# A change to a kernel

A Trainium2 kernel in raw Bass. Each change is traced through the code before it is run; then its result is given, and at the end why.

## The inputs

From the reference program:

~~~python
D_MODEL = 1024
BATCH = 1
SEQ = 512
DEPTH = 1
HEAD_DIM = 64
Q_BLOCK = 128
A_HEADS = 4
A_PATTERNS = ((128, 1), (512, 4), (2048, 16))
A_GROUPS = 3
A_WIDTH = A_HEADS * HEAD_DIM
B_HEADS = 4
B_WIDTH = B_HEADS * HEAD_DIM
IDX_HEADS = 4
IDX_DIM = 64
TOPK_MAX = 256
C_HEADS = 4
C_WIDTH = C_HEADS * HEAD_DIM
C_LORA_W = 32
C_LORA_A = 32
C_LORA_G = 64
C_LORA_V = 16
C_IN = 3 * C_WIDTH + C_LORA_W + C_LORA_A + C_LORA_G
C_GN_EPS = 64e-5
D_HEADS = 4
D_INNER = D_HEADS * HEAD_DIM
D_GROUPS = 2
D_STATE = 64
D_CONV = 4
D_CHUNK = 128
D_XBC = D_INNER + 2 * D_GROUPS * D_STATE
D_NORM_EPS = 1e-5
N_BRANCH = 4
BRANCH_WIDTH = 256
N_EXPERT_GROUPS = 4
EXPERTS_PER_GROUP = 8
N_EXPERTS = N_EXPERT_GROUPS * EXPERTS_PER_GROUP
TOP_K_EXPERTS = 2
D_EXPERT = 512
MOE_BLOCK = 128
LN_EPS = 1e-5
DEEPNORM_ALPHA = (2 * DEPTH) ** 0.25
DEEPNORM_BETA = (8 * DEPTH) ** -0.25
IN_WIDTH = sum(size for _, size in IN_SEGMENTS)
_first_inputs = first_inputs
_narrow_inputs = first_inputs
def setup_inputs(seed=0):
    out = dict(first_inputs(seed))
    for name, value in second_inputs(seed + 1).items():
        if name != "x":
            out[name + "_2"] = value
    return out
def setup_inputs(seed=0):
    import zlib
    import numpy as np
    out = dict(_drawn_inputs(seed))
    spreads = {}
    factors = {'ctx_2': 8.0,
     'c_ctx_2': 5.579,
     'b_ada_2': 8.0,
     'g_attn_2': 8.0,
     'w_in_2': 3.884,
     'g_qa_2': 8.0,
     'w_uq_2': 8.0,
     'g_kva_2': 8.0,
     'w_ukv_2': 6.491,
     'g_mla_q_2': 8.0,
     'g_mla_k_2': 8.0,
     'g_na_q_2': 8.0,
     'g_na_k_2': 8.0,
     'rpb_2': 8.0,
     'w_mla_o_2': 6.539,
     'w_na_o_2': 4.628,
     'w_out_2': 3.965,
     'g_mlp_2': 6.758}
    for name, (base, spread) in spreads.items():
        noise = np.random.default_rng([zlib.crc32(name.encode()), seed]).standard_normal(out[name].shape)
        drawn = base * np.exp(spread * noise) if base else spread * noise
        out[name] = jnp.asarray(drawn.astype(out[name].dtype))
    for name, factor in factors.items():
        out[name] = (out[name] * factor).astype(out[name].dtype)
    return out
~~~

## The kernel

This version passes the check below. Parts that the changes do not touch are left out, as marked.

~~~python
from contextlib import ExitStack
import concourse.bass as bass
from concourse import mybir
F32 = mybir.dt.float32
I32 = mybir.dt.int32
U32 = mybir.dt.uint32
ALU = mybir.AluOpType
ACT = mybir.ActivationFunctionType
AX = mybir.AxisListType.X
P = 128
BANK = 512
BANKS = 8
T = 512
TT = T // P
D = 1024
DK = D // P
HD = 64
RING = 4
DEEP = 5
MERGED = 3
TILE = DK * BANK
# ... lines 22 to 32 left out
C_W = 256
# ... lines 34 to 37 left out
OFF_GATES = OFF_DT + 4
# ... lines 39 to 51 left out
    def __init__(self, pe, evac, on, tile=None, after=(), needs=(), other=None, pool="", reads=(), dma=False):
        self.dma, self.awaited = dma, None
        self.pe, self.evac, self.on, self.tile, self.other = pe, evac, on, tile, other
        self.after, self.needs, self.pool, self.reads = tuple(after), tuple(needs), pool, tuple(reads)
class Entry:
    def __init__(self, head, parts, n, turns, masks=None):
        self.head, self.parts, self.n, self.turns, self.masks = head, parts, n, turns, masks
class Quad:
    def __init__(self, steps, weigh, out, width):
        self.steps, self.weigh, self.out, self.width = steps, weigh, out, width
# ... lines 62 to 79 left out
        self.eng, self.sem, self.n = eng, sem, 0
# ... lines 81 to 84 left out
    def post(self, ins):
        self.n += 1
        ins.then_inc(self.sem, 1)
# ... lines 88 to 92 left out
        self.sig = Signals(self.nc, self.name)
        return self
    def sb(self, name, shape, dt=F32):
        return self.ctx.enter_context(self.nc.sbuf_tensor(f"{self.name}_{name}", shape, dt))
# ... lines 97 to 103 left out
        self.tiles, self.groups_done = tiles, groups_done
# ... lines 105 to 119 left out
        _, k, n = self.tiles[i]
# ... lines 121 to 138 left out
def group(pe, evac, on, tile=None, after=(), needs=(), other=None, pool="", reads=(), dma=False):
    return Group(pe, evac, on, tile, after, needs, other, pool, reads, dma)
# ... lines 141 to 150 left out
def products(M, name, groups, tiles=0, pools=ALL_BANKS, extra=None):
    nc, W = M.nc, M.weights
    sig, base = Signals(nc, name), M.groups
# ... lines 154 to 156 left out
    made = []
# ... lines 158 to 178 left out
        for on in "vsg":
# ... lines 180 to 185 left out
    with nc.Block() as block:
# ... lines 187 to 206 left out
        def mover(eng, on):
# ... lines 208 to 221 left out
            for g in groups:
                if g.dma and g.on == on and g.awaited is None:
# ... lines 224 to 237 left out
def move(eng, out, in_, scale=None):
    if on_scalar(eng):
        return eng.activation(out, in_, ACT.Copy, scale=1.0 if scale is None else scale)
# ... lines 241 to 245 left out
        last = pe.matmul(out, lhsT, rhs, start=(j == 0), stop=(j == len(pairs) - 1))
    return last
def column_groups(M, tile, c0, width, xT, out, on="v", scale=None, rows=T, evac=None, needs=()):
# ... lines 249 to 253 left out
        def pe(pe_, bank, r0=r0, n=n):
            return matmuls(pe_, bank[0:width, 0:n],
                           [(w[:, j, c0:c0 + width], xT[:, j, r0:r0 + n]) for j in range(k)])
        def ev(eng, bank, link, r0=r0, n=n):
            if evac:
                return evac(eng, bank[0:width, 0:n], link, r0, n)
            return move(eng, out[:, r0:r0 + n], bank[0:width, 0:n], scale)
        groups.append(group(pe, ev, on, tile, needs=needs))
    return groups
def row_groups(M, tile, c0, width, xT, outs, on="vs", rows=T, evac=None, needs=()):
# ... lines 264 to 267 left out
        def pe(pe_, bank, t=t):
            return matmuls(pe_, bank[:, 0:width],
                           [(xT[:, j, t * P:(t + 1) * P], w[:, j, c0:c0 + width]) for j in range(k)])
        def ev(eng, bank, link, t=t):
            if evac:
                return evac(eng, bank[:, 0:width], link, t)
            return move(eng, outs(t), bank[:, 0:width])
        groups.append(group(pe, ev, on[t % len(on)], tile, needs=needs))
    return groups
def transposes(M, src, dst, rows, cols, on="vs", evac=None, needs=None):
# ... lines 278 to 285 left out
            def ev(eng, bank, link, j=j, t0=t0, n=n):
                if evac:
                    return evac(eng, bank[:, 0:n * P], link, j, t0, n)
                return move(eng, dst(j, t0, n), bank[:, 0:n * P])
# ... lines 290 to 292 left out
def attend(M, st, name, quads, heads, nk, chunks, bufs=None, pool="scores"):
    slots = 3
    S, PT = bufs or (st.sb(f"{name}_S", [P, slots, heads, nk]), st.sb(f"{name}_PT", [P, 2, 2, chunks, 2 * P]))
# ... lines 296 to 299 left out
    steps = [(q, x, entries) for q, quad in enumerate(quads) for x, entries in enumerate(quad.steps)]
    N = len(steps)
    masked = steps[0][2][0].masks is not None
    scored, maxed, exped, normed, turned, weighed = {}, {}, {}, {}, {}, {}
# ... lines 304 to 340 left out
        def ev(dve, _, link):
            link(dve.reciprocal(scale[:, i % 4, :], total[:, i % 4, :]))
            for e, entry in enumerate(steps[i][2]):
                s = S[:, i % slots, e, 0:entry.n]
                last = dve.tensor_scalar(s, s, scale[:, i % 4, e:e + 1], None, ALU.mult)
            return last
        normed[i] = group(None, ev, "v", after=(exped[i],))
# ... lines 348 to 411 left out
def first_constants(M, st, pool):
    link = Chain(pool, st.sig["made"])
# ... lines 414 to 416 left out
        link(pool.affine_select(out=ap, in_=ap, compare_op=op, fill=fill_value, base=0, pattern=pattern,
                                channel_multiplier=1))
    fill(M.ident[:, :], 0.0)
    keep(M.ident[:, :], [[-1, P]], 1.0, ALU.not_equal)
    pool.sem_inc(st.sig["ident"], 1)
# ... lines 422 to 427 left out
    nc, link = M.nc, Chain(pool, sig["windows"])
    def keep(ap, pattern, base, cm, fill_value):
        link(pool.affine_select(out=ap, in_=ap, compare_op=ALU.is_ge, fill=fill_value, base=base,
                                pattern=pattern, channel_multiplier=cm))
# ... lines 432 to 451 left out
def load_x(M, st):
    sig, ada = st.sig, M.ada
# ... lines 454 to 464 left out
    first = gs[0].pe
    def first_pe(pe, bank):
        pe.wait_ge(sig["ident"], 1)
# ... lines 468 to 484 left out
def branch_a_in(M, qT, kT, v, extra):
# ... lines 486 to 490 left out
        dst, scale = (qT, HD ** -0.5) if lo < nq else (kT, None)
        def ev(eng, bank, link, r0, n, g=g, x=x, dst=dst, scale=scale):
            out = dst[:, x, :]
            if g:
                c = 4 if g == 1 else 16
                out, bank = class_order(out, g), bank.rearrange("p (i c) -> p i c", c=c)
            return move(eng, out, bank, scale)
        gs += column_groups(M, t0 + 3 * (lo // BANK), lo % BANK, P, M.xT, None, "vs"[(lo // P) % 2], evac=ev)
    for g in range(A_G):
        tile, c0 = t0 + 9 + 3 * (g // 2), (g % 2) * A_W
        w = M.weights.view(tile)
        for t in range(TT):
            def pe(pe_, bank, g=g, t=t, w=w, c0=c0):
                for j in range(DK):
                    left = class_tokens(M.xT[:, j, :], g, t)
# ... lines 506 to 515 left out
def branch_a_scores(M, st, qT, kT, S, band, block, stats):
    top = st.sb("top", [P, A_G, TT, A_H])
    gs, done = [], []
    for pair in range(2):
        for g, tiles in ((0, (0, 1)), (0, (2, 3)), (1, range(TT)), (2, range(TT))):
# ... lines 521 to 532 left out
            def masked(dve, bank, link, g=g, tiles=tiles, blocks=blocks, c0=c0, heads=heads):
# ... lines 534 to 554 left out
def branch_a_mix(M, st, stats, factor, done):
# ... lines 556 to 559 left out
    work = st.sb("work", [P, TT, A_H])
# ... lines 561 to 601 left out
    ready = []
# ... lines 603 to 609 left out
def branch_a_out(M, st, S, v, factor, ready, oT):
    PT = st.sb("PT", [P, 2, A_COLS])
# ... lines 612 to 614 left out
        def scale(dve, _, link, h=h):
# ... lines 616 to 624 left out
    for h in range(A_H):
        pair, side = h // 2, h % 2
# ... lines 627 to 639 left out
        def weigh(pe, bank, pair=pair):
# ... lines 641 to 646 left out
            for g, c0 in ((1, 7 * P), (2, 11 * P)):
                for t in range(TT):
                    for x in range(2):
                        h, half = 2 * pair + x, slice(x * HD, (x + 1) * HD)
                        right = PT[:, x, c0 + t * P:c0 + (t + 1) * P]
                        if g == 2:
                            right = right.rearrange("p (c i) -> p c i", c=4)
# ... lines 654 to 657 left out
        weighed.append(group(weigh, lambda eng, bank, link, pair=pair: move(eng, oT[:, pair, :], bank), "v",
                             needs=turns[h - 1] + turns[h]))
        gs += [scales[h - 1], scales[h], *turns[h - 1], *turns[h], weighed[-1]]
    return gs
def branch_b_in(M, qT, kT, v, iqT, ikT, iw):
# ... lines 663 to 671 left out
    def both(pe, bank):
        for j in range(DK):
            for half in (0, HD):
                last = pe.matmul(bank[half:half + HD, :], w[:, j, 0:HD], M.xT[:, j, :], start=j == 0, stop=j == DK - 1)
        return last
# ... lines 677 to 679 left out
def branch_b_index(M, st, iqT, ikT, iw, mask):
    relu = st.sb("relu", [P, 4, 9 * P])
    top = st.sb("top", [P, 8])
    first = group(None, lambda dve, _, link: dve.tensor_copy(mask[:, 0, 0:P], M.causal[:, :]), "v")
# ... lines 684 to 693 left out
            def add(dve, _, link, t=t, h=h, n=n, r0=r0):
                s, r = mask[:, t, 0:n], relu[:, h, r0:r0 + n]
                if h == 0:
                    return dve.tensor_scalar(s, r, iw[:, t, h:h + 1], None, ALU.mult)
                return dve.scalar_tensor_tensor(s, r, iw[:, t, h:h + 1], s, ALU.mult, ALU.add)
            adds.append(group(None, add, "v", after=(logits[-1], *adds)))
        def choose(dve, _, link, t=t, n=n):
# ... lines 701 to 709 left out
def branches_ab(M, oT_a, oT_b, big, c_in, c_extra):
    nc = M.nc
    with Stage(nc, "ab") as st:
# ... lines 713 to 717 left out
        S = big[:, 0:A_H * A_COLS].rearrange("p (h n) -> p h n", h=A_H)
        with Stage(nc, "a") as sa:
# ... lines 720 to 746 left out
            mix, ready = branch_a_mix(M, sa, stats, factor, done)
# ... lines 748 to 752 left out
        mask = st.sb("mask", [P, TT, T])
# ... lines 754 to 757 left out
        for pair in range(2):
            for t0 in range(0, TT, 2):
                steps = []
                for t in (t0, t0 + 1):
                    n, entries = (t + 1) * P, []
                    for h in (2 * pair, 2 * pair + 1):
                        half = slice((h % 2) * HD, (h % 2 + 1) * HD)
                        entries.append(Entry(h, [(0, b_qT[half, pair, t * P:n], b_kT[half, pair, 0:n], n)], n,
                                             [(s * P, P, 0, s) for s in range(t + 1)], [(0, n, mask[:, t, 0:n])]))
# ... lines 767 to 772 left out
        with Stage(nc, "b_att") as sb:
            products(M, "b_att", sum(attend(M, sb, "b", quads, 2, T, TT), []), pools=PAIRED_BANKS)
CH = 64
# ... lines 776 to 800 stand in the diff
        link(pool.memset(pair[0:HD, 0:1], 1.0))
        link(pool.memset(pair[HD:P, 1:2], 1.0))
    return masks
def gate_and_out(M, t0, n, xT, oT, merged, sg, tmp, used, halves, gate_fn=None):
# ... lines 805 to 844 left out
        done = upto
    return out
def branches(M, oT, merged):
# ... lines 848 to 856 stand in the diff
        cols = sf.sb("cols", [P, 5, 2])
        mu = sf.sb("mu", [P, 7])
        lora = sf.sb("lora", [P, C_W])
        pc = big[:, 0:7 * (T + 1)].rearrange("p (c n) -> p c n", c=7)
        def small(sp):
            s = sf.sig["small"]
            for j, n in enumerate(("c_w0", "c_a0", "c_kk", "c_ka", "c_rk")):
                sp.dma_start(cols[:, j, :], A[n]).then_inc(s, 16)
            sp.dma_start(mu[:, :], A["c_mu"]).then_inc(s, 16)
            sp.dma_start(lora[0:32, :], A["c_w2"][0]).then_inc(s, 16)
            sp.dma_start(lora[32:64, :], A["c_a2"][0]).then_inc(s, 16)
            sp.dma_start(lora[64:P, :], A["c_g2"][0]).then_inc(s, 16)
            sp.wait_ge(s, 9 * 16)
        def c_in():
            t0, gs = M.weights.taken, []
# ... lines 872 to 893 stand in the diff
    z = 6144
    mix, b_hat, k_hat, rk, decay = part(z, 7), *(part(z + 3584 + i * 1024, 2) for i in range(4))
    inv_T, inv, xT, xz = (squares(z + i * 2048) for i in range(4))
    u0, u, y = (work[:, z + 2048 + i * 1024:z + 3072 + i * 1024].rearrange("p (t n) -> p t n", t=TT) for i in range(3))
    state = work[:, z + 5120:z + 5632].rearrange("p (a h n) -> p a h n", a=2, h=4)
    faded = work[:, z + 5632:z + 5888].rearrange("p (h n) -> p h n", h=4)
    bonus = st.sb("bonus", [P, TT, 4])
    ends = st.sb("ends", [P, 2, NCH])
# ... lines 902 to 908 stand in the diff
        sp.dma_start(gw[:, :], row_bcast(A["c_gn_w"][0], C_W)).then_inc(sig["gains"], 16)
        sp.dma_start(gb[:, :], row_bcast(A["c_gn_b"][0], C_W)).then_inc(sig["gains"], 16)
        ssm.loads(sp)
    operands, ready = rwkv_operands(M, pc, mu, mix, steps, cols, lora, heads, pair, reset, r_hat, a_hat, b_hat, k_hat,
                                    rk, decay, ends, g_rows, bonus)
    v = mix[:, 4:6, :]
    rows = []
    for src, dst in ((b_hat, b_rows), (k_hat, k_rows), (v, v_rows)):
        rows += transposes(M, lambda c, t, src=src: src[:, c, t * P:(t + 1) * P],
                           lambda t, c0, n, dst=dst: dst[:, t, :], 2, TT, on="s", needs=[ready] * 2)
# ... lines 919 to 944 stand in the diff
    fill, used = [], []
    for n in range(2):
        fill += gate_and_out(M, t0 + 3 * n, n, M.xT, oT[n], merged, gates[0], gates[1], used, False)
    late = [[g] for g in ssm.projections(t0 + 6, inverted)]
    a, b = 9, 20
    gs = woven(operands, fill[:a]) + woven([rows[i:i + 2] for i in range(0, 12, 2)] + [outer], []) \
        + woven(inverse, fill[a:b]) + woven(scan, fill[b:] + late[:2]) + woven(output, late[2:]) + turned
    products(M, "c_p", gs, tiles=12, extra={"sync": loads, "gpsimd": ssm.constants, "late": ssm.landed})
def rwkv_operands(M, pc, mu, mix, steps, cols, lora, heads, pair, reset, r_hat, a_hat, b_hat, k_hat, rk, decay, ends,
# ... lines 954 to 980 left out
        def pe_gates(pe, bank, i=i):
# ... lines 982 to 986 left out
        gated.append(group(pe_gates, lambda act, bank, link, i=i: act.activation(
            g_rows[:, 2 * i:2 * i + 2, :].rearrange("p t n -> p (t n)"), bank, ACT.Copy), "s", needs=(lows,)))
# ... lines 989 to 1029 left out
    def hats(dve, _, link):
        link.post(dve.tensor_tensor(k_hat[:, :, :], k_hat[:, :, :], grow[:, :, :], ALU.mult))
        link.post(dve.tensor_tensor(r_hat, r, decay[:, :, :], ALU.mult))
        for c in range(2):
            link.post(dve.scalar_tensor_tensor(a_hat[:, c, :], kk[:, c, :], -1.0, prev[:, c, :], ALU.mult, ALU.mult))
        link.post(dve.tensor_copy(ends[:, :, :], decay[:, :, :].rearrange("p c (k n) -> p c k n", n=CH)[:, :, :, CH - 1]))
        last = dve.tensor_tensor(b_hat[:, :, :], a[:, :, :], grow[:, :, :], ALU.mult)
        dve.wait_ge(link.sem, link.n)
        return last
# ... lines 1039 to 1093 stand in the diff
    steps, states, lasts = [[cleared]], (cleared,), []
    for c in range(NCH):
        t, pb, par = c // 2, (c % 2) * CH, c % 2
        now = slice(c * CH, (c + 1) * CH)
        mine = state[:, par, :, :]
        def pe_u0(pe, bank, t=t, pb=pb, now=now, mine=mine):
# ... lines 1100 to 1113 stand in the diff
        def pe_y(pe, bank, t=t, pb=pb, now=now, mine=mine):
# ... lines 1115 to 1122 stand in the diff
        if c + 1 == NCH:
            steps += [[first], [second], [third]]
            lasts.append(third)
            break
        def fade(dve, _, link, par=par, c=c):
            for h in range(4):
                h0 = (h % 2) * HD
                last = dve.tensor_scalar(faded[h0:h0 + HD, h, :], state[h0:h0 + HD, par, h, :],
                                         ends[h0:h0 + HD, h // 2, c:c + 1], None, ALU.mult)
# ... lines 1132 to 1136 left out
        def pe_state(pe, bank, t=t, pb=pb):
            for h in range(4):
                out, two, one = bank[:, h * HD:(h + 1) * HD], slice((h // 2) * P, (h // 2 + 1) * P), slice(h * HD, (h + 1) * HD)
# ... lines 1140 to 1142 left out
        def advance(dve, bank, link, par=par, c=c):
            for h in range(4):
                h0 = (h % 2) * HD
                last = dve.scalar_tensor_tensor(state[h0:h0 + HD, 1 - par, h, :], bank[h0:h0 + HD, h * HD:(h + 1) * HD],
                                                ends[h0:h0 + HD, h // 2, c:c + 1], faded[h0:h0 + HD, h, :],
                                                ALU.mult, ALU.add)
                if h < 3:
                    link.post(last)
            dve.wait_ge(link.sem, link.n)
            return last
        moved = group(pe_state, advance, "v", needs=(second,), after=(fades,))
        steps += [[first, fades], [second], [moved, third]]
# ... lines 1155 to 1164 stand in the diff
    def per_tile(x):
        return x[:, :].unsqueeze(1).to_broadcast([P, 2, C_W])
    def moments(dve, link, i):
        yi, q, at = yh[:, 8 * i:8 * i + 8, :], sq.rearrange("p (h n) -> p h n", n=HD), slice(8 * i, 8 * i + 8)
        if i == 0:
            link(dve.memset(eps[:, :], 64e-5))
        link(dve.tensor_reduce(s[:, 0, at], yi, AX, ALU.add))
        link(dve.tensor_scalar(s[:, 0, at], s[:, 0, at], 1.0 / HD, None, ALU.mult))
# ... lines 1173 to 1178 left out
        after=(counted[i],)) for i in range(2)]
    def finish(dve, link, i):
        yi, at, rows = yh[:, 8 * i:8 * i + 8, :], slice(8 * i, 8 * i + 8), slice(2 * i, 2 * i + 2)
# ... lines 1182 to 1196 left out
        self.M, self.sig = M, st.sig
# ... lines 1198 to 1209 left out
        self.sq = work[:, z + 2048:z + 3072].rearrange("p (x n) -> p x n", x=8)
# ... lines 1211 to 1216 left out
        self.mask = st.sb("mask", [P, P])
        self.dtl_rows = st.sb("dtl_rows", [P, 2, TT, 4])
        self.s = st.sb("d_s", [P, 2, 8])
        self.eps = st.sb("d_eps", [P, 1])
# ... lines 1221 to 1231 left out
        link = Chain(pool, self.sig["ssm_masks"])
        link(pool.memset(self.mask[:, :], 1.0))
        link(pool.affine_select(out=self.mask[:, :], in_=self.mask[:, :], compare_op=ALU.is_ge, fill=0.0,
                                base=0, pattern=[[1, P]], channel_multiplier=-1))
        link(pool.memset(self.eps[:, :], 1e-5))
    def projections(self, t0, free):
        M = self.M
# ... lines 1239 to 1246 left out
def branch_d(M, st, oT, merged, gates, ssm):
    t0 = M.weights.taken
    fill = gate_and_out(M, t0, 2, M.xT, oT[2], merged, gates[0], gates[1], [], True)
    conv, made, spread_ = mamba_conv(M, ssm)
# ... lines 1251 to 1258 left out
    output, normed = mamba_output(M, ssm, done)
# ... lines 1260 to 1269 left out
def mamba_conv(M, ssm):
    pre, cw, cb, xbc, small, dtl, dt_raw = ssm.pre, ssm.cw, ssm.cb, ssm.xbc, ssm.small, ssm.dtl, ssm.dt_raw
    x, e, u, d, ln, one = (ssm.chain[:, i, :] for i in range(6))
# ... lines 1273 to 1334 left out
        def pe_(pe, bank):
            for t in range(TT):
                last = matmuls(pe, bank[:, t * HD:(t + 1) * HD],
                               [(wts[:, h % 2, s, (t - s) * P:(t - s + 1) * P], xdt[:, s, h * HD:(h + 1) * HD])
                                for s in range(t + 1)])
            return last
# ... lines 1341 to 1345 left out
    steps = [[scaled_x] + gap(0)]
# ... lines 1347 to 1349 left out
        def weigh(dve, bank, link, h=h, s=s, i=i, n=n):
# ... lines 1351 to 1362 left out
def mamba_output(M, ssm, done):
    y, sq, s = ssm.y, ssm.sq, ssm.s
# ... lines 1365 to 1378 left out
def merge_groups(M, tile_of, xT, oT, merged, sg, tmp, tiles, needs=(), free=()):
# ... lines 1380 to 1393 left out
                def ev(eng, bank, link, slot=slot, n=n, t=t, cols=cols):
                    if n == 0:
                        return eng.tensor_tensor(merged[:, t, cols], sg[:, slot, :], bank, ALU.mult)
                    link(eng.tensor_tensor(tmp[:, slot, :], sg[:, slot, :], bank, ALU.mult))
                    return eng.tensor_tensor(merged[:, t, cols], merged[:, t, cols], tmp[:, slot, :],
                                             ALU.add)
# ... lines 1400 to 1406 left out
def merged_parts(M, t0, xT, oT, merged, S, made, R, p1, sg, tmp, begun=0):
    free, used, blocks = (), [[], []], []
    for n in range(begun, len(oT)):
        at = t0 + 3 * (n - begun)
# ... lines 1411 to 1419 left out
            def ev(eng, bank, link):
                if n == 0:
                    return eng.tensor_tensor(merged[:, t, cols], s, bank, ALU.mult)
                link(eng.tensor_tensor(tmp[:, x, :], s, bank, ALU.mult))
                return eng.tensor_tensor(merged[:, t, cols], merged[:, t, cols], tmp[:, x, :], ALU.add)
# ... lines 1425 to 1434 left out
def merge(M, name, xT, oT, merged):
    with Stage(M.nc, name) as st:
# ... lines 1437 to 1439 left out
        R = two_sums([st.sb(f"right{i}", [P, TILE // 2])[:, :] for i in range(2)])
        S = four_sums(st.sb("rows", [P, TILE]))
        made = row_sums(row_quarters(xT), S)
# ... lines 1443 to 1445 left out
def half_transposes(M, src, dst, r, on="vs", needs=(), after=(), evac=None):
    gs = []
    for j in range(0, DK, 2):
        def pe(pe_, bank, j=j):
# ... lines 1450 to 1454 left out
        def ev(eng, bank, link, j=j):
            both = bank.rearrange("p (k n) -> p k n", k=2)
            if evac is None:
                return move(eng, dst[:, j:j + 2, r * T // 2:(r + 1) * T // 2], both)
            link.post(evac(eng, dst[:, j, r * T // 2:(r + 1) * T // 2], both[:, 0, :], j))
            return evac(eng, dst[:, j + 1, r * T // 2:(r + 1) * T // 2], both[:, 1, :], j + 1)
# ... lines 1461 to 1465 left out
def row_sums(a, S, after=()):
    a11, a12, a21, a22 = a
    one = group(None, lambda dve, _, link: dve.tensor_tensor(S[0], a21, a22, ALU.add), "v", after=after)
    two = group(None, lambda dve, _, link: dve.tensor_tensor(S[1], S[0], a11, ALU.subtract), "v", after=(one,))
    three = group(None, lambda dve, _, link: dve.tensor_tensor(S[2], a11, a21, ALU.subtract), "v", after=after)
    four = group(None, lambda dve, _, link: dve.tensor_tensor(S[3], a12, S[1], ALU.subtract), "v", after=(two,))
# ... lines 1472 to 1477 left out
def seven(M, ta, tb, a, S, made, R, p1, out, done=None, after=None, free=()):
# ... lines 1479 to 1481 left out
    made = made or [()] * 4
    old = after or [()] * 2
    def product(x, left, right, ev, on, needs, after=()):
        return group(lambda pe, bank: matmuls(pe, bank, [(left[:, j, x * P:(x + 1) * P], right[:, j, :])
                                                         for j in range(half)]),
                     ev, on, max(ta, tb), other=min(ta, tb), needs=needs, after=after)
    def pair(left, right, ev, on, needs, after=lambda x: ()):
        return [product(x, left, right, lambda eng, bank, link, x=x: ev(eng, bank, link, x), on, needs, after(x))
                for x in range(2)]
    def right(i, reads, after=()):
# ... lines 1492 to 1522 left out
    one = pair(a11, b11, lambda act, bank, link, x: act.activation(p1[x], bank, ACT.Copy), "s", (), lambda x: old[x])
    two = pair(a12, b21, c11, "v", (), lambda x: (one[x], *old[x]))
# ... lines 1525 to 1532 left out
    four = pair(a22, R[1], lambda dve, bank, link, x: last(dve, bank, link, x, 1, 0), "v", (r4,), lambda x: (svn[x],))
# ... lines 1534 to 1538 left out
def layer_norm(M, name, x, tiles, gain, bias):
    nc = M.nc
    with Stage(nc, name) as st:
# ... lines 1542 to 1545 left out
        eps = st.sb("eps", [P, 1])
        sig = st.sig
        with nc.Block() as block:
# ... lines 1549 to 1553 left out
            def _(act):
                act.wait_ge(sig["stats"], 1)
                act.activation(rs[:, :], mv[:, :, 1], ACT.Sqrt, bias=eps[:, :]).then_inc(sig["std"], 1)
# ... lines 1557 to 1586 left out
        self.token = st.sb("token", [P, TT], I32)
        self.sig = st.sig
def mixer_out(M, merged, route):
    nc, A, C = M.nc, M.A, M.context
    with Stage(nc, "wout") as st:
        sig = st.sig
# ... lines 1593 to 1595 left out
        S = four_sums(merged[:, :, :].rearrange("p t d -> p (t d)"))
        R = two_sums([st.sb(f"right{i}", [P, TILE // 2])[:, :] for i in range(2)])
        parts = st.sb("parts", [P, 2, 5, BANK])
        t0 = M.weights.taken
        M.early = t0 + 2
# ... lines 1601 to 1614 left out
        made = row_sums(a, S, tuple(top + rest))
        out, ends, _ = seven(M, t0, t0 + 1, a, S, made, R, [parts[:, x_, 4, :] for x_ in range(2)],
                             lambda x_, i, j: parts[:, x_, 2 * i + j, :], done)
# ... lines 1618 to 1635 left out
        normed = [group(None, lambda dve, _, link, t=t: normalise(dve, link, t), "v", after=(roots[t],))
                  for t in range(TT)]
# ... lines 1638 to 1661 left out
def router(M, st, route, t0, turned):
# ... lines 1663 to 1708 left out
    def tokens(pool):
# ... lines 1710 to 1727 left out
        for t in range(TT):
            for c in range(2):
                pool.indirect_dma_start(
                    out=M.slot_token, out_offset=bass.IndirectOffsetOnAxis(route.dest[:, c, t:t + 1], 0),
                    in_=token[:, t:t + 1], in_offset=None).then_inc(C.sig["slots"], 16)
# ... lines 1733 to 1911 left out
def spare_experts(M, st, route, slot_rows, idx, xg, xgT, sg, h, hT, y, loose, main):
# ... lines 1913 to 1924 left out
    with nc.Block() as block:
# ... lines 1926 to 1946 left out
            def product(out, left, w, chunks, done_):
                for half in range(w.shape[2] // BANK):
                    last = matmuls(pe, out[:, half * BANK:(half + 1) * BANK],
                                   [(left(k), w[:, k, half * BANK:(half + 1) * BANK]) for k in range(chunks)])
                last.then_inc(sig[done_], 1)
# ... lines 1952 to 1980 left out
        def _(act):
            def body(n):
# ... lines 1983 to 1987 left out
                act.activation(hT, h_ps, ACT.Copy).then_inc(sig["h_moved"], 1)
                act.wait_ge(sig["d_done"], n + 2)
                act.wait_ge(sig["y_out"], (n + 1) * 16)
                act.activation(y, y_ps, ACT.Copy).then_inc(sig["y"], 1)
# ... lines 1992 to 2001 left out
            act.activation(done[:, :], M.ident[0:1, 0:1], ACT.Copy).then_inc(sig["done"], 1)
# ... lines 2003 to 2031 left out
    def add(dve, link, t):
        dve.wait_ge(sig[f"y{t}"], 32)
        for c in range(2):
            link(dve.scalar_tensor_tensor(x[:, t, :], yg[:, c, t, :], route.gate[:, c, t:t + 1],
                                          x[:, t, :], ALU.mult, ALU.add))
        link.post(dve.bn_stats(stats[:, t, 0, :], x[:, t, 0:BANK]))
        link(dve.bn_stats(stats[:, t, 1, :], x[:, t, BANK:D]))
        return dve.bn_aggr(mv[:, t, :], stats[:, t, :, :])
# ... lines 2040 to 2063 left out
MH, QK, NOPE, ROPE = 8, 96, 64, 32
# ... lines 2065 to 2292 left out
    def ev(eng, bank, link, j, t0, n):
        dst = hT[:, j, t0 * P:(t0 + n) * P]
        if by_row:
            dst = dst.rearrange("p (c r) -> p r c", r=ROWS)
            bank = bank.rearrange("p (r c) -> p r c", r=ROWS)
        return scaled(eng, dst, bank, gain[:, j, s:s + 1], mod[:, shift + j, s:s + 1])
# ... lines 2299 to 2326 left out
def latent_attention(M, L, l, hT, y, sums):
    nc, A, half = M.nc, M.A, TILE // 2
    yT, work_rows = y[:, 0, :, :], y[:, 1, :, :].rearrange("p k n -> p (k n)")
    with Stage(nc, f"mla{l}") as st:
# ... lines 2331 to 2341 left out
        PT = heads[:, 0:8 * TA * P].rearrange("p (q h c n) -> p q h c n", q=2, h=2, c=TA)
# ... lines 2343 to 2413 left out
            def ev(eng, bank, link):
                for j in range(2):
                    last = scaled(eng, ckvT[:, j, 2 * r * P:2 * (r + 1) * P], bank[:, 2 * j * P:2 * (j + 1) * P],
                                  g_col[:, 6 + j:7 + j])
                    if j == 0:
                        link.post(last)
                return last
# ... lines 2421 to 2424 left out
            def ev(eng, bank, link, t, x=x):
                b = bank.rearrange("p (h x n) -> p h x n", h=4, n=HD)
                kh = k[:, t, x * 4 * QK:(x + 1) * 4 * QK].rearrange("p (h n) -> p h n", n=QK)
                vh = v[:, t, x * 4 * HD:(x + 1) * 4 * HD].rearrange("p (h n) -> p h n", n=HD)
                link.post(move(eng, kh[:, :, 0:NOPE], b[:, :, 0, :]))
                link.post(move(eng, kh[:, :, NOPE:QK], k_r[:, t, :].unsqueeze(1).to_broadcast([P, 4, ROPE])))
                eng.wait_ge(link.sem, link.n)
                return move(eng, vh, b[:, :, 1, :])
# ... lines 2433 to 2636 left out
    def ev(eng, bank, link, t, half):
        cols = slice(half * BANK, (half + 1) * BANK)
        link(eng.tensor_tensor(bank, bank, gt[:, cols], ALU.mult))
        return eng.tensor_tensor(x[:, t, cols], x[:, t, cols], bank, ALU.add)
# ... lines 2641 to 2644 left out
    def ev(eng, bank, link):
        if on_scalar(eng):
            link(eng.activation(dst, bank, ACT.Relu))
            return eng.activation(dst, dst, ACT.Square)
        link(eng.tensor_scalar(dst, bank, 0.0, None, ALU.max))
        return eng.tensor_tensor(dst, dst, dst, ALU.mult)
# ... lines 2651 to 2683 left out
    def product(p, x, left, right, ev, on, needs, after=()):
        def pe(pe_, bank):
            for h in range(2):
                c = (2 * x + h) * P
                last = matmuls(pe_, bank[:, h * rows:(h + 1) * rows],
                               [(left[:, j, c:c + P], right[:, j, :]) for j in range(half)])
            return last
        return group(pe, lambda eng, bank, link: ev(eng, bank.rearrange("p (c n) -> p c n", c=2), link), on,
                     t0 + 2 * p + 1, other=t0 + 2 * p, needs=needs, after=after)
# ... lines 2693 to 2695 left out
        def ev(dve, _, link):
            if i == 1:
                W.arrived(dve, t0 + 2 * p)
                W.arrived(dve, t0 + 2 * p + 1)
            return left_sum(i, link, dve, S, *a(p))
        return group(None, ev, "v", reads=reads, after=after)
    def right(i, after):
        def ev(dve, _, link):
            if i == 1:
                return dve.tensor_tensor(R[0], b[1], b[0], ALU.subtract)
            if i == 2:
                return dve.tensor_tensor(R[1], b[3], R[0], ALU.subtract)
            if i == 3:
                return dve.tensor_tensor(R[2], b[3], b[1], ALU.subtract)
            return dve.tensor_tensor(R[3], b[2], R[1], ALU.subtract)
# ... lines 2711 to 2783 left out
    def product(k, x, left, right, ev, on, needs, after=()):
        return group(lambda pe, bank: matmuls(pe, bank, [(left[:, j, x * P:(x + 1) * P], right[:, j, :])
                                                         for j in range(half)]),
                     ev, on, t0 + 2 * k + 1, other=t0 + 2 * k, needs=needs, after=after)
# ... lines 2788 to 2794 left out
        def ev(dve, _, link):
            if i == 1:
                W.arrived(dve, t0 + 2 * k)
                W.arrived(dve, t0 + 2 * k + 1)
            return right_sum(i, link, dve, R, *b(k))
# ... lines 2800 to 2810 left out
            def ev(eng, bank, link, k=k):
                if k == 0:
                    return move(eng, v, bank)
                total = eng.tensor_tensor(v, v, bank, ALU.add)
                if then is None:
                    return total
                link(total)
                return then(eng, link, x)
# ... lines 2819 to 2842 left out
        def both(n, left, right, needs, then=None, after=lambda x: ()):
            gs.extend(add(n, x, left, right, needs, then if ends else None, after(x) if ends else ())
                      for x in range(2))
# ... lines 2846 to 2991 left out
def context_sections(M, st, tile):
# ... lines 2993 to 3038 left out
    def normed(name, l, i, n, made=None, wait=None):
# ... lines 3040 to 3055 left out
            def ev(eng, bank, link, t, half=half):
                b = bank.rearrange("p (h x n) -> p h x n", h=4, n=HD)
                kh = k[:, t, half * 4 * QK:(half + 1) * 4 * QK].rearrange("p (h n) -> p h n", n=QK)
                vh = v[:, t, half * 4 * HD:(half + 1) * 4 * HD].rearrange("p (h n) -> p h n", n=HD)
                link(move(eng, kh[:, :, 0:NOPE], b[:, :, 0, :]))
                link(move(eng, kh[:, :, NOPE:QK], k_r[:, t, :].unsqueeze(1).to_broadcast([P, 4, ROPE])))
                return move(eng, vh, b[:, :, 1, :])
# ... lines 3063 to 3182 left out
def late_context(M, st):
# ... lines 3184 to 3192 left out
    def load(sp):
# ... lines 3194 to 3196 left out
        for p0 in (0, HD):
            sp.dma_start(col_gain[p0:p0 + HD, 2:3], A["g_na_k_2"][1].rearrange("n -> n ()")).then_inc(sig["c_gains"], 16)
# ... lines 3199 to 3213 left out
        def ev(eng, bank, link, t, half=half):
            b = bank.rearrange("p (h x n) -> p h x n", h=4, n=HD)
            kh = k[:, t, half * 4 * QK:(half + 1) * 4 * QK].rearrange("p (h n) -> p h n", n=QK)
            vh = v[:, t, half * 4 * HD:(half + 1) * 4 * HD].rearrange("p (h n) -> p h n", n=HD)
            link.post(move(eng, kh[:, :, 0:NOPE], b[:, :, 0, :]))
            link.post(move(eng, kh[:, :, NOPE:QK], k_r[:, t, :].unsqueeze(1).to_broadcast([P, 4, ROPE])))
            eng.wait_ge(link.sem, link.n)
            return move(eng, vh, b[:, :, 1, :])
# ... lines 3222 to 3268 left out
        def sb(name, shape, dt=F32):
            return ctx.enter_context(nc.sbuf_tensor(name, shape, dt))
# ... lines 3271 to 3387 left out
~~~

## The check

Each version is built for the chip and then run in the instruction-level simulator with its race detector on. The run must end, and the outputs must be finite and agree with the reference within bounds. A version can fail by a data race, a semaphore race, a deadlock, NaN or inf, wrong values, a read of memory that it has not written, or a refusal by the build. The simulator fills memory that was never written with NaN and refuses most reads of bytes that still belong to an earlier tile.

## Change 1, to the kernel above

~~~diff
--- before.py
+++ after.py
@@ -776,25 +776,32 @@
 NCH = T // CH
 def row_bcast(dram, n):
     return bass.AP(dram.tensor, dram.offset, [[0, P], [1, n]])
-def rwkv_masks(M, st, upper, upper_eq, level, reset, heads, pair):
+def rwkv_masks(M, st, full, upper, upper_eq, level, eye, reset, heads, pair):
     def masks(pool):
         link = Chain(pool, st.sig["masks"])
         def keep(ap, pattern, base, cm, op=ALU.is_ge):
             link(pool.affine_select(out=ap, in_=ap, compare_op=op, fill=0.0, base=base,
                                     pattern=pattern, channel_multiplier=cm))
-        for m, op in ((upper, ALU.is_gt), (upper_eq, ALU.is_ge), (heads, None)):
+        def both(dst, m):
+            for p0 in (0, CH):
+                link(pool.tensor_copy(dst[p0:p0 + CH, :], m[p0:p0 + CH, p0:p0 + CH]))
+        both(eye, M.ident)
+        for dst, op in ((upper, ALU.is_gt), (upper_eq, ALU.is_ge), (None, None)):
+            m = full if op else heads
             link(pool.memset(m[:, :], 1.0))
             keep(m[:, :], [[-CH, 2], [0, CH]], 0, 1)
             keep(m[:, :], [[CH, 2], [0, CH]], CH - 1, -1)
             if op:
                 keep(m[:, :], [[1, P]], 0, -1, op)
+                both(dst, m)
         for i in range(6):
             b = 1 << i
-            m = level[:, i, :]
+            m = full[:, :]
             link(pool.memset(m, 1.0))
             keep(m, [[-2 * b, P // (2 * b)], [0, 2 * b]], 0, 1)
             keep(m, [[2 * b, P // (2 * b)], [0, 2 * b]], b - 1, -1)
             keep(m, [[0, P // (2 * b)], [1, 2 * b]], -b, 0)
+            both(level[:, i, :], full)
         link(pool.memset(reset[:, :], 1.0))
         link(pool.memset(reset[:, :].rearrange("p (c n) -> p c n", n=CH)[:, :, 0:1], 0.0))
         link(pool.memset(pair[:, :], 0.0))
@@ -848,9 +855,11 @@
     nc, A = M.nc, M.A
     with Stage(nc, "c_first") as sf:
         big = sf.sb("big", [P, 4 * 16 * P])
-        level = sf.sb("level", [P, 6, P])
-        upper = sf.sb("upper", [P, P])
-        upper_eq = sf.sb("upper_eq", [P, P])
+        level = sf.sb("level", [P, 6, CH])
+        full = sf.sb("full", [P, P])
+        upper = sf.sb("upper", [P, CH])
+        upper_eq = sf.sb("upper_eq", [P, CH])
+        eye = sf.sb("eye", [P, CH])
         heads = sf.sb("heads", [P, P])
         pair = sf.sb("pair", [P, 2])
         reset = sf.sb("reset", [P, T])
@@ -872,22 +881,22 @@
             for c in range(7):
                 gs += column_groups(M, t0 + 3 * (c // 4), (c % 4) * P, P, M.xT, pc[:, c, 1:T + 1], "s")
             return with_ada(M, gs, t0, 2, "s")
-        masks = rwkv_masks(M, sf, upper, upper_eq, level, reset, heads, pair)
+        masks = rwkv_masks(M, sf, full, upper, upper_eq, level, eye, reset, heads, pair)
         branches_ab(M, oT[0], oT[1], big, c_in, {"sync": small, "gpsimd": masks})
         with Stage(nc, "cd") as st:
             work = st.sb("work", [P, 4096 + 2048 + 8192])
             gates = [work[:, 4096 + i * D:4096 + (i + 1) * D].rearrange("p (s n) -> p s n", s=4) for i in range(2)]
             ssm = Ssm(M, st, big, work)
-            branch_c(M, st, oT, big, work, pc, level, upper, upper_eq, heads, pair, reset, cols, mu, lora, merged,
-                     gates, ssm)
+            branch_c(M, st, oT, big, work, pc, level, upper, upper_eq, eye, heads, pair, reset, cols, mu, lora,
+                     merged, gates, ssm)
             branch_d(M, st, oT, merged, gates, ssm)
-def branch_c(M, st, oT, big, work, pc, level, upper, upper_eq, heads, pair, reset, cols, mu, lora, merged, gates,
-             ssm):
+def branch_c(M, st, oT, big, work, pc, level, upper, upper_eq, eye, heads, pair, reset, cols, mu, lora, merged,
+             gates, ssm):
     A, sig, W = M.A, st.sig, M.weights
     def part(a, k):
         return work[:, a:a + k * T].rearrange("p (k n) -> p k n", k=k)
     def squares(a):
-        return work[:, a:a + 16 * P].rearrange("p (x n) -> p x n", x=16)
+        return work[:, a:a + 16 * CH].rearrange("p (x n) -> p x n", x=16)
     r_hat, a_hat = part(0, 2), part(1024, 2)
     b_rows, k_rows = (work[:, 2048 + i * 1024:3072 + i * 1024].rearrange("p (t n) -> p t n", t=TT) for i in range(2))
     v_rows, g_rows = (oT[i][:, :, :].rearrange("p k n -> p (k n)").rearrange("p (t n) -> p t n", t=TT) for i in (2, 3))
@@ -902,7 +911,7 @@
     gw, gb = st.sb("gw", [P, C_W]), st.sb("gb", [P, C_W])
     s = st.sb("s", [P, 3, 16])
     eps = st.sb("eps", [P, 1])
-    MT, NT, RBT, RKT = [big[:, i * 16 * P:(i + 1) * 16 * P].rearrange("p (a t h n) -> p a t h n", a=2, t=TT, h=2)
+    MT, NT, RBT, RKT = [big[:, i * 2048:i * 2048 + 16 * CH].rearrange("p (a t h n) -> p a t h n", a=2, t=TT, h=2)
                         for i in range(4)]
     steps = [big[:, i * 1024:(i + 1) * 1024].rearrange("p (c n) -> p c n", c=2) for i in range(8)]
     def loads(sp):
@@ -919,26 +928,26 @@
     outer = []
     for dst, left, right, mask in ((MT, b_hat, a_hat, upper), (NT, k_hat, a_hat, upper),
                                    (RBT, b_hat, r_hat, upper_eq), (RKT, k_hat, r_hat, upper_eq)):
-        for par in range(2):
-            for t2 in range(0, TT, 2):
-                def pe_(pe, bank, left=left, right=right, par=par, t2=t2):
-                    for x in range(4):
-                        t, hh = t2 + x // 2, x % 2
-                        h0, at = par * HD, slice(t * P, (t + 1) * P)
-                        last = pe.matmul(bank[:, x * P:(x + 1) * P], left[h0:h0 + HD, hh, at],
-                                         right[h0:h0 + HD, hh, at], start=True, stop=True)
-                    return last
-                def ev(eng, bank, link, dst=dst, par=par, t2=t2, mask=mask):
-                    return eng.tensor_tensor(
-                        dst[:, par, t2:t2 + 2, :, :].rearrange("p t h n -> p (t h) n"),
-                        bank.rearrange("p (x n) -> p x n", n=P),
-                        mask[:, :].unsqueeze(1).to_broadcast([P, 4, P]), ALU.mult)
-                outer.append(group(pe_, ev, "v", needs=ready, after=ready))
+        for t2 in range(0, TT, 2):
+            def pe_(pe, bank, left=left, right=right, t2=t2):
+                for x in range(4):
+                    t, hh = t2 + x // 2, x % 2
+                    for par, c in ((0, 0), (1, 1), (0, 1), (1, 0)):
+                        h0, at = par * HD, slice(t * P + c * CH, t * P + (c + 1) * CH)
+                        last = pe.matmul(bank[c * CH:(c + 1) * CH, (4 * par + x) * CH:(4 * par + x + 1) * CH],
+                                         left[h0:h0 + HD, hh, at], right[h0:h0 + HD, hh, at], start=True, stop=True)
+                return last
+            def ev(eng, bank, link, dst=dst, t2=t2, mask=mask):
+                return eng.tensor_tensor(
+                    dst[:, :, t2:t2 + 2, :, :].rearrange("p a t h n -> p a (t h) n"),
+                    bank.rearrange("p (a x n) -> p a x n", a=2, n=CH),
+                    mask[:, :].unsqueeze(1).unsqueeze(1).to_broadcast([P, 2, 4, CH]), ALU.mult)
+            outer.append(group(pe_, ev, "v", needs=ready, after=ready))
     made = tuple(rows + outer)
-    inverse, inverted = rwkv_inverse(M, MT, level, inv, inv_T, xT, xz, made)
+    inverse, inverted = rwkv_inverse(M, MT, level, eye, inv, inv_T, xT, xz, made)
     scan, scanned = rwkv_scan(M, r_hat, a_hat, ends, b_rows, k_rows, v_rows, NT, RBT, RKT, inv_T, u0, u, state, faded,
                               y, made, inverted)
-    output, normed = rwkv_output(M, sig, y, v_rows, g_rows, bonus, xz, s, gw, gb, eps, scanned)
+    output, normed = rwkv_output(M, sig, y, v_rows, g_rows, bonus, work[:, z + 7680:z + 8192], s, gw, gb, eps, scanned)
     turned = transposes(M, lambda t, j: y[:, t, j * P:(j + 1) * P],
                         lambda j, a, n: oT[2][:, j, a * P:(a + n) * P], TT, 2, needs=[(normed,)] * TT)
     t0 = W.taken
@@ -1039,55 +1048,55 @@
     hatted = group(None, hats, "v", after=(decayed, united))
     ready = (hatted, bonused, *gated)
     return [mixed + [lows], rates, gated + [squared], norms + [summed, decayed], [modded], [united, bonused], [hatted]], ready
-def rwkv_inverse(M, MT, level, inv, inv_T, xT, xz, made):
+def rwkv_inverse(M, MT, level, eye, inv, inv_T, xT, xz, made):
     m = MT[:, :, :, :, :].rearrange("p a t h n -> p (a t h) n")
-    eye = M.ident[:, :].unsqueeze(1).to_broadcast([P, 4, P])
-    def four(buf, q):
-        return buf[:, 4 * q:4 * q + 4, :]
+    eyes_ = eye[:, :].unsqueeze(1).to_broadcast([P, 8, CH])
+    def eight(buf, q):
+        return buf[:, 8 * q:8 * q + 8, :]
     def masked(lv, q, after):
         return group(None, lambda dve, _, link: dve.tensor_tensor(
-            four(xT, q), four(m, q), level[:, lv, :].unsqueeze(1).to_broadcast([P, 4, P]), ALU.mult), "v", after=after)
+            eight(xT, q), eight(m, q), level[:, lv, :].unsqueeze(1).to_broadcast([P, 8, CH]), ALU.mult), "v", after=after)
     def product(q, left, right, ev, on, needs, after=()):
         def pe_(pe, bank):
-            for x in range(4):
-                last = pe.matmul(bank[:, x * P:(x + 1) * P], left[:, 4 * q + x, :],
-                                 M.ident[:, :] if right is None else right[:, 4 * q + x, :], start=True, stop=True)
+            for x in range(8):
+                for p0 in (0, CH):
+                    at = slice(p0, p0 + CH)
+                    last = pe.matmul(bank[at, x * CH:(x + 1) * CH], left[at, 8 * q + x, :],
+                                     eye[at, :] if right is None else right[at, 8 * q + x, :], start=True, stop=True)
             return last
-        return group(pe_, lambda eng, bank, link: ev(eng, bank.rearrange("p (x n) -> p x n", n=P)), on, needs=needs,
+        return group(pe_, lambda eng, bank, link: ev(eng, bank.rearrange("p (x n) -> p x n", n=CH)), on, needs=needs,
                      after=after)
     def add(buf, q):
-        return lambda dve, bank: dve.tensor_tensor(four(buf, q), bank, four(buf, q), ALU.add)
-    quarters = [masked(0, q, made) for q in range(4)]
-    eyes = [group(None, lambda dve, _, link, q=q: dve.tensor_copy(four(inv, q), eye), "v", after=made) for q in range(4)]
-    first = [group(None, lambda dve, _, link, q=q: dve.tensor_tensor(four(inv_T, q), four(xT, q), eye, ALU.add), "v",
-                   after=(quarters[q],)) for q in range(4)]
-    ones = [product(q, xT, None, add(inv, q), "v", (quarters[q],), (eyes[q],)) for q in range(4)]
-    steps = [quarters + eyes + first + ones]
+        return lambda dve, bank: dve.tensor_tensor(eight(buf, q), bank, eight(buf, q), ALU.add)
+    halves = [masked(0, q, made) for q in range(2)]
+    eyes = [group(None, lambda dve, _, link, q=q: dve.tensor_copy(eight(inv, q), eyes_), "v", after=made) for q in range(2)]
+    first = [group(None, lambda dve, _, link, q=q: dve.tensor_tensor(eight(inv_T, q), eight(xT, q), eyes_, ALU.add), "v",
+                   after=(halves[q],)) for q in range(2)]
+    ones = [product(q, xT, None, add(inv, q), "v", (halves[q],), (eyes[q],)) for q in range(2)]
+    steps = [halves + eyes + first + ones]
     inv_made, inv_T_made = ones, first
-    nxt = [masked(1, q, (ones[q], first[q])) for q in range(4)]
+    nxt = [masked(1, q, (ones[q], first[q])) for q in range(2)]
     steps.append(nxt)
     for lv in range(1, 6):
-        quarters = nxt
-        xzs = [product(q, xT, inv, lambda act, bank, q=q: act.activation(four(xz, q), bank, ACT.Copy), "s",
-                       (quarters[q], inv_made[q])) for q in range(4)]
+        halves = nxt
+        xzs = [product(q, xT, inv, lambda act, bank, q=q: act.activation(eight(xz, q), bank, ACT.Copy), "s",
+                       (halves[q], inv_made[q])) for q in range(2)]
         steps.append(xzs)
         if lv < 5:
             inv_made = [product(q, inv_T, xz, add(inv, q), "v", (xzs[q], inv_T_made[q]), (inv_made[q],))
-                        for q in range(4)]
+                        for q in range(2)]
             steps.append(inv_made)
-            nxt = [masked(lv + 1, q, (xzs[q],)) for q in range(4)]
+            nxt = [masked(lv + 1, q, (xzs[q],)) for q in range(2)]
             steps[-1] = inv_made + nxt
         inv_T_made = [product(q, xz, inv_T, add(inv_T, q), "v", (xzs[q], inv_T_made[q]), (inv_T_made[q],))
-                      for q in range(4)]
+                      for q in range(2)]
         steps.append(inv_T_made)
     return steps, tuple(inv_T_made)
 def rwkv_scan(M, r_hat, a_hat, ends, b_rows, k_rows, v_rows, NT, RBT, RKT, inv_T, u0, u, state, faded, y, made,
               inverted):
     def token(buf, t, h, pb):
-        return buf[:, h % 2, t, h // 2, pb:pb + CH]
+        return buf[pb:pb + CH, h % 2, t, h // 2, :]
     def clear(dve, _, link):
-        link.post(dve.memset(u0[:, :, :], 0.0))
-        link.post(dve.memset(u[:, :, :], 0.0))
         link(dve.memset(state[:, :, :, :], 0.0))
         return dve.memset(faded[:, :, :], 0.0)
     cleared = group(None, clear, "v", after=inverted)
@@ -1100,14 +1109,14 @@
             for h in range(4):
                 out = bank[pb:pb + CH, h * HD:(h + 1) * HD]
                 pe.matmul(out, a_hat[:, h // 2, now], mine[:, h, :], start=True, stop=False)
-                last = pe.matmul(out, token(NT, t, h, pb), v_rows[:, t, h * HD:(h + 1) * HD], start=False, stop=True)
+                last = pe.matmul(out, token(NT, t, h, pb), v_rows[pb:pb + CH, t, h * HD:(h + 1) * HD], start=False, stop=True)
             return last
         first = group(pe_u0, lambda dve, bank, link, t=t, pb=pb: dve.tensor_copy(
             u0[pb:pb + CH, t, :], bank[pb:pb + CH, 0:C_W]), "v", needs=states + (made if c == 0 else ()))
         def pe_u(pe, bank, t=t, pb=pb):
             for h in range(4):
-                last = pe.matmul(bank[pb:pb + CH, h * HD:(h + 1) * HD], inv_T[:, 8 * (h % 2) + 2 * t + h // 2, pb:pb + CH],
-                                 u0[:, t, h * HD:(h + 1) * HD], start=True, stop=True)
+                last = pe.matmul(bank[pb:pb + CH, h * HD:(h + 1) * HD], inv_T[pb:pb + CH, 8 * (h % 2) + 2 * t + h // 2, :],
+                                 u0[pb:pb + CH, t, h * HD:(h + 1) * HD], start=True, stop=True)
             return last
         second = group(pe_u, lambda dve, bank, link, t=t, pb=pb: dve.tensor_copy(
             u[pb:pb + CH, t, :], bank[pb:pb + CH, 0:C_W]), "v", needs=(first,))
@@ -1115,8 +1124,8 @@
             for h in range(4):
                 out, one = bank[pb:pb + CH, h * HD:(h + 1) * HD], slice(h * HD, (h + 1) * HD)
                 pe.matmul(out, r_hat[:, h // 2, now], mine[:, h, :], start=True, stop=False)
-                pe.matmul(out, token(RBT, t, h, pb), u[:, t, one], start=False, stop=False)
-                last = pe.matmul(out, token(RKT, t, h, pb), v_rows[:, t, one], start=False, stop=True)
+                pe.matmul(out, token(RBT, t, h, pb), u[pb:pb + CH, t, one], start=False, stop=False)
+                last = pe.matmul(out, token(RKT, t, h, pb), v_rows[pb:pb + CH, t, one], start=False, stop=True)
             return last
         third = group(pe_y, lambda act, bank, link, t=t, pb=pb: act.activation(
             y[pb:pb + CH, t, :], bank[pb:pb + CH, 0:C_W], ACT.Copy), "s", needs=(second,))
@@ -1155,10 +1164,9 @@
         states = (moved,)
         lasts.append(third)
     return steps, tuple(lasts)
-def rwkv_output(M, sig, y, v_rows, g_rows, bonus, xz, s, gw, gb, eps, scanned):
+def rwkv_output(M, sig, y, v_rows, g_rows, bonus, sq, s, gw, gb, eps, scanned):
     yh = y[:, :, :].rearrange("p t (h n) -> p (t h) n", n=HD)
     vh = v_rows[:, :, :].rearrange("p t (h n) -> p (t h) n", n=HD)
-    sq = xz[:, 12:16, :].rearrange("p x n -> p (x n)")
     half = 2 * C_W
     def per_head(x, i):
         return x[:, 8 * i:8 * i + 8].unsqueeze(2).to_broadcast([P, 8, HD])
~~~

### Trace

1. The diff, hunk by hunk.
- `rwkv_masks`: new scratch `full` and new `eye`; `both` copies the two diagonal 64×64 blocks into a [128, 64] mask on GpSimd through `link`.
- `branches`: `level`, `upper`, `upper_eq` shrink to 64 columns; `full` [128,128] and `eye` [128,64] are added.
- Calls pass `full` and `eye`; `squares` shrinks to 16·64 = 1024 columns at the same starts.
- `MT, NT, RBT, RKT` become 1024 columns each, at `big` offsets 0, 2048, 4096, 6144.
- `outer`: the `par` loop moves inside `pe_`; 8 groups instead of 16; `sq` is passed as `work[:, z + 7680:z + 8192]`.
- `rwkv_inverse`: two halves of eight 64-wide blocks, each matmul on partitions `p0:p0 + CH`.
- `rwkv_scan`: `token` and the right operands are sliced to `pb:pb + CH`; the memsets of `u0` and `u` are removed.
- `rwkv_output`: takes `sq` as an argument.

2. Masks. Every new instruction goes through `link`, as the old ones do, including `both(eye, M.ident)`. Copies keep partitions: `dst[0:64, :]` from `m[0:64, 0:64]`, `dst[64:128, :]` from `m[64:128, 64:128]`. Start partitions are 0 and 64, all in SBUF, legal for GpSimd. `M.ident` is written in `first_constants` on the same engine in an earlier block. `full` is memset, kept, then copied, for `upper`, `upper_eq`, and for levels 0 to 5; each rewrite follows the linked copies. The third tuple has `op` None, so `m = heads` and no `both` call with `dst` None occurs. Level blocks are at most 2·32 = 64 wide, so the diagonal blocks hold the whole mask. The body of `Chain` is mostly left out. Space: 6·64 + 2·64 columns are freed, 128 + 64 added, a net shrink.

3. Layout of `work`, z = 6144. `inv_T` is z..z+1024, `inv` z+2048..3072, `xT` z+4096..5120, `xz` z+6144..7168. `sq` was `xz[:, 12:16, :]` = z+6144+1536..z+8192 = z+7680..z+8192, the same bytes as the new slice. Each new square lies inside its old range, so no new overlap with `u0`, `u`, `y`, `state` or `faded` arises.

4. `outer` indices. For `t2` = 0, x = 0: t = 0, hh = 0. (par, c) = (0,0) writes partitions 0:64, columns 0:64; (1,1) writes 64:128, columns 256:320; (0,1) writes 64:128, columns 0:64; (1,0) writes 0:64, columns 256:320. For x = 3: columns 192:256 and 448:512. All 128×512 elements are written once, each by a single `start=True, stop=True` matmul, so nothing accumulates. The evacuation view `p (a x n)` is [128, 2, 4, 64]; `dst[:, :, t2:t2 + 2, :, :]` merges (t h) with strides 128 and 64, contiguous, the same shape. Values match `token`: partition `pb`, parity `h % 2`, `h // 2`.

5. Do two row tiles write one bank × quadrant in `outer`? The operands are `left[h0:h0 + HD, ...]` with `h0 = par * HD`. The Trainium skill, TensorE: Matmul & The Clock Gate, states that the row of the tile comes from the operands' start partition, and that matmuls in distinct row groups run concurrently, started about 4 ns apart. So par = 0 is the row tile at 0 and par = 1 the row tile at 64. Before the change `par` was a group-level loop, and each group's bank took one row tile only. Now one `bank` takes both:
- matmul 1, (0,0): row 0, quadrants 0–1;
- matmul 2, (1,1): row 64, quadrants 2–3;
- matmul 3, (0,1): row 0, quadrants 2–3;
- matmul 4, (1,0): row 64, quadrants 0–1.
Matmuls 2 and 3 are neighbours, use different row tiles, and write quadrants 2–3 of the same bank. Matmuls 1 and 4 share quadrants 0–1 the same way, and matmul 4 is followed by x+1's (0,0), row 0 on quadrants 0–1. The body of `pe_` holds no wait; only `last` carries a signal. The Trainium skill, PSUM — Partial Sum Buffer, states that different row tiles may not access one bank at once, that software must synchronise them, and that two such writes of one tiling mode into one bank × quadrant raise the collision error; disjoint columns do not help. Program order of starts does not keep them apart, since they overlap in flight. The suspicion holds: a bank conflict in the first `outer` group (`MT`, `t2` = 0), and in all eight.

6. `rwkv_inverse`. In `product`, p0 = 0 reads rows 0:64 and writes `bank[0:64, ...]`; p0 = 64 reads rows 64:128 and writes `bank[64:128, ...]`. The two row tiles share a bank but stay on quadrants 0–1 and 2–3, so the bank × quadrant rule is met; by the coarser whole-bank wording this is a second conflict, later than step 5. Index 8q + x spans 0..15 over (a t h), matching `8 * (h % 2) + 2 * t + h // 2` in `pe_u`. Columns reach 8·64 = 512. Dependencies per q are those of the old quarters. DVE inputs all start at partition 0.

7. `rwkv_scan` matmuls. In `pe_u0` with c = 0 (pb = 0), `a_hat[:, h // 2, now]` and `mine[:, h, :]` contract over 128 partitions, then `token(NT, ...)` [64, 64] with `v_rows[0:64, ...]` accumulates onto the same `out`. With c = 1 the second matmul uses rows 64:128 and writes partitions 64:128. The 128-row matmul occupies the rows of the 64-row one, so they are not disjoint row tiles; whether mixed tile sizes in one bank conflict, the Trainium skill does not say. This comes after `outer` in any case, since the scan needs `made` and `inverted`.

8. Removed memsets. `u0[pb:pb + CH, t, :]` is written by `first` before `pe_u` reads those partitions; `u[pb:pb + CH, t, :]` by `second` before `pe_y`. The body of `pe_state` is left out; it slices no `pb` in its printed line. If it reads all 128 partitions of `u`, the other half holds old finite data from `mix` (z..z+3584) and `b_hat` (z+3584..z+4608), which would give wrong values; this cannot be settled from the printed lines. Ordering: `cleared` keeps `after=inverted`, and `first` for c = 0 has `states = (cleared,)`, so the write of `u0` over `inv` still follows the inverse. The wait inside `link(dve.memset(state...))` remains.

9. Weighing. Shapes, partitions and space give the build no printed ground for refusal. The first fault in execution order is step 5: neighbouring matmuls from row tiles 0 and 64 into the same quadrants of one bank, with no wait between them on any schedule. The doubts of steps 6 to 8 come later and are only possible. The version is expected to fail with a PSUM bank conflict in the `outer` groups.

Verdict before the run: it fails with a data race (chance of passing: 14 in 100).

### Result

The version failed with a data race.

~~~text
PsumBankConflict: PSUM bank conflict (core 0): PE WRITE(ps) and the earlier PE WRITE(ps) both use PSUM bank 7, partitions 64-95, and nothing orders them: the earlier instruction is PE instruction #1126 and engine PE is only synchronized with PE instructions through #1110. PSUM collision: two Tensor Engine matmuls from different row tiles (stationary operands at SBUF partitions 64 and 0, tiling mode 64x64) write the same PSUM bank quadrant (partitions 64-127 and 64-127) without ordering. The PE array runs different row tiles of one tiling mode concurrently; on trn2 this is NRT error 1004 (PSUM_COLLISION) at 4 or more fp32 columns per matmul and silently wrong sums at 1-2 columns.
Prior Instruction I-2866 :  PE Matmult out=[dt.float32@ps_set+265984:[[4096, 64], [1, 64]]] in=[dt.float32@cd_work_set+918592:[[14336, 64], [1, 64]], dt.float32@cd_work_set+927296:[[14336, 64], [1, 64]]] start_tensor_calc=True stop_tensor_calc=True tile_size=(64, 64) tile_position=(64, 64) 
Current Instruction I-2867 :  PE Matmult out=[dt.float32@ps_set+265728:[[4096, 64], [1, 64]]] in=[dt.float32@cd_work_set+1088:[[14336, 64], [1, 64]], dt.float32@cd_work_set+9792:[[14336, 64], [1, 64]]] start_tensor_calc=True stop_tensor_calc=True tile_size=(64, 64) tile_position=(0, 64) 
~~~

## Trying a fix

Step 5 found it: I-2866 is (1,1) at tile (64, 64), I-2867 is (0,1) at tile (0, 64), x = 0 of `MT`, bank 7, 256 columns apart. A repair must keep each bank to one `par`, leaving the 64-column layout intact.

~~~diff
--- before.py
+++ after.py
@@ -929,18 +929,18 @@
     for dst, left, right, mask in ((MT, b_hat, a_hat, upper), (NT, k_hat, a_hat, upper),
                                    (RBT, b_hat, r_hat, upper_eq), (RKT, k_hat, r_hat, upper_eq)):
-        for t2 in range(0, TT, 2):
-            def pe_(pe, bank, left=left, right=right, t2=t2):
-                for x in range(4):
-                    t, hh = t2 + x // 2, x % 2
-                    for par, c in ((0, 0), (1, 1), (0, 1), (1, 0)):
+        for par in range(2):
+            def pe_(pe, bank, left=left, right=right, par=par):
+                for x in range(8):
+                    t, hh = x // 2, x % 2
+                    for c in range(2):
                         h0, at = par * HD, slice(t * P + c * CH, t * P + (c + 1) * CH)
-                        last = pe.matmul(bank[c * CH:(c + 1) * CH, (4 * par + x) * CH:(4 * par + x + 1) * CH],
+                        last = pe.matmul(bank[c * CH:(c + 1) * CH, x * CH:(x + 1) * CH],
                                          left[h0:h0 + HD, hh, at], right[h0:h0 + HD, hh, at], start=True, stop=True)
                 return last
-            def ev(eng, bank, link, dst=dst, t2=t2, mask=mask):
+            def ev(eng, bank, link, dst=dst, par=par, mask=mask):
                 return eng.tensor_tensor(
-                    dst[:, :, t2:t2 + 2, :, :].rearrange("p a t h n -> p a (t h) n"),
-                    bank.rearrange("p (a x n) -> p a x n", a=2, n=CH),
-                    mask[:, :].unsqueeze(1).unsqueeze(1).to_broadcast([P, 2, 4, CH]), ALU.mult)
+                    dst[:, par, :, :, :].rearrange("p t h n -> p (t h) n"),
+                    bank.rearrange("p (x n) -> p x n", n=CH),
+                    mask[:, :].unsqueeze(1).to_broadcast([P, 8, CH]), ALU.mult)
             outer.append(group(pe_, ev, "v", needs=ready, after=ready))
     made = tuple(rows + outer)
~~~

Each `outer` group now starts every operand at `par * HD`, so its bank sees one row tile. Eight groups of sixteen matmuls still fill 512 columns and the same `dst` elements. The inverse keeps row tiles 0 and 64 on separate quadrants, as matmuls 1 and 2 of the failing group did unflagged. The remaining risks are the mixed 128-row and 64-row accumulation in the scan and the left-out part of `pe_state`, which likely slices by `pb`. Chance of passing: 83 in 100.

The patched version passed the check.

The run confirms that one `par` per bank removes the collision, and it passes the whole check, though the patched version was not run on a chip. It cures the fault and keeps the 64-column layout and eight `outer` groups. It gives up alternating row tiles inside a group. "must keep each bank to one `par`" is too strong: a semaphore wait between the row tiles would also do. The forecast's reading of `pe_state` is a guess at left-out lines.

## Why change 1 failed

The rule comes from the Trainium skill, PSUM — Partial Sum Buffer: unordered writes from different row tiles of one tiling mode into one bank × quadrant collide, even on disjoint columns; at 64 columns a chip would report the error too. Before the change, the group-level `par` protected these lines. AWS's wording there keeps row tiles off a shared bank altogether, and `product` in `rwkv_inverse` still shares one across quadrants.

The trace in hindsight. Step 5 decided it, with its matmuls 2 and 3 in the first `outer` group. The patch touches only `outer`, so the patched version still has what steps 6, 7 and 8 doubted: two row tiles on separate quadrants in `product`, mixed 128-row and 64-row matmuls in the scan, and no memsets of `u0` and `u`. The check accepts all three; steps 6 and 7 stay open for a chip. Resting on left-out lines: step 2 (`Chain`, the block that writes `M.ident`), step 5's "only `last` carries a signal", and step 8 (`pe_state`).

To carry over. When a loop over 32-row or 64-row operand slices moves inside one group's matmul body, list the operand start partition and the output quadrants of each matmul. Two different row tiles of one tiling mode must not write the same bank × quadrant without a wait or an explicit drain between them, whatever their columns.
